# A change to a kernel

A Trainium2 kernel in raw Bass. Each change is traced through the code before it is run; then its result is given, and at the end why.

## The inputs

From the reference program:

~~~python
D_MODEL = 1024
BATCH = 1
SEQ = 1024
DEPTH = 1
DEC_BATCH = 8
DEC_SEQ = 1
PAST_LEN = 8192
PAGE_SIZE = 128
D_MIX = D_MODEL
C_A = D_MIX // 2
C_B = D_MIX - C_A
HEAD_A = 64
H_A = C_A // HEAD_A
LORA_DECAY = 32
LORA_AAA = 32
LORA_GATE = 96
N_SHIFT = 3 * C_A + LORA_DECAY + LORA_AAA + LORA_GATE
N_IN = N_SHIFT + 2 * C_B
SPLIT_A = (C_A, 2 * C_A, 3 * C_A, 3 * C_A + LORA_DECAY, 3 * C_A + LORA_DECAY + LORA_AAA)
CONV_W = 4
LRU_BLOCKS = 8
LRU_BW = C_B // LRU_BLOCKS
LRU_C = 8.0
N_GROUPS = 4
EXP_PER_GROUP = 4
N_EXPERTS = N_GROUPS * EXP_PER_GROUP
TOP_K = 2
D_EXPERT = 256
ALPHA = (2 * DEPTH) ** 0.25
BETA = (8 * DEPTH) ** -0.25
LN_EPS = 1e-5
GN_EPS = 64e-5
kernel_name = "hymba_rwkv7_rglru_hmoe_deepnorm_step"
~~~

The reference program's inputs, by name, type and shape:

~~~text
x_prompt: float32 [1, 1024, 1024]
x_sample: float32 [8, 1, 1024]
c_prompt: float32 [1, 1024]
c_sample: float32 [8, 1024]
state_wkv: float32 [1, 8, 8, 64, 64]
state_shift: float32 [1, 8, 1024]
state_conv: float32 [1, 8, 3, 512]
state_lru: float32 [1, 8, 512]
w_ada: float32 [1, 1024, 6144]
b_ada: float32 [1, 6144]
w_in: float32 [1, 1024, 2720]
mu_shift: float32 [1, 1696]
w0: float32 [1, 512]
w_decay_up: float32 [1, 32, 512]
a0: float32 [1, 512]
w_a_up: float32 [1, 32, 512]
w_g_up: float32 [1, 96, 512]
k_k: float32 [1, 512]
k_a: float32 [1, 512]
r_k: float32 [1, 8, 64]
lnx_gain: float32 [1, 512]
lnx_bias: float32 [1, 512]
conv_w: float32 [1, 4, 512]
conv_b: float32 [1, 512]
w_rgate: float32 [1, 8, 64, 64]
b_rgate: float32 [1, 512]
w_igate: float32 [1, 8, 64, 64]
b_igate: float32 [1, 512]
lru_lambda: float32 [1, 512]
w_out: float32 [1, 1024, 1024]
ln1_gain: float32 [1, 1024]
ln1_bias: float32 [1, 1024]
w_router_group: float32 [1, 1024, 4]
b_router_group: float32 [1, 4]
w_router_expert: float32 [1, 1024, 16]
b_router_expert: float32 [1, 16]
w_exp_gate: float32 [1, 16, 1024, 256]
w_exp_up: float32 [1, 16, 1024, 256]
w_exp_down: float32 [1, 16, 256, 1024]
ln2_gain: float32 [1, 1024]
ln2_bias: float32 [1, 1024]
~~~

## The kernel

This version passes the check below. Parts that the changes do not touch are left out, as marked.

~~~python
from contextlib import ExitStack
import numpy as np
import concourse.bass as bass
from concourse import mybir
ALU = mybir.AluOpType
ACT = mybir.ActivationFunctionType
F32 = mybir.dt.float32
I32 = mybir.dt.int32
U32 = mybir.dt.uint32
AX_X = mybir.AxisListType.X
P = 128
D_MODEL = 1024
KC = D_MODEL // P
SEQ = 1024
DEC = 8
NTOK = SEQ + DEC
NCOL = NTOK + DEC
NJ = 4
HEAD = 64
CHUNK = 64
HALF = 512
GRP = 256
PAD = 3
NEXP = 16
DEXP = 256
ALPHA = 2 ** 0.25
DECAY = float(np.exp(-0.5))
LN_EPS = 1e-5
GN_EPS = 64e-5
COLS = [(0, 348), (348, 348), (696, 344)]
NMOD = 2048
COLT = 32
# ... lines 33 to 38 stand in the diff
NPRM = 18
ARENA = 53000
class Signal:
    def __init__(self, ctx, nc, name):
        self.sem = ctx.enter_context(nc.semaphore(name))
        self.n = 0
    def on(self, ins, k=1):
        ins.then_inc(self.sem, k)
        self.n += k
def build(nc, x_all, c_t, shift_t, wkv0, conv0, lru0, state_conv, w_ada, b_ada, w_in, w_lo, prm, mu_lo,
          w_wa_up, w_g_up, w_rg, w_ig, w_out, ln_rows, w_rt, b_rt, w_gu, w_dn,
          y_all, wkvp_o, wkvs_o, shift_o, conv_o, convs_o, lru_o):
    lane_scr = nc.dram_tensor("lane_scr", (64, 1024), F32, kind="Internal").ap()
    q_scr = nc.dram_tensor("q_scr", (6, 32, P), F32, kind="Internal").ap()
    y_scr = nc.dram_tensor("y_scr", (32, P), F32, kind="Internal").ap()
    mod_scr = nc.dram_tensor("mod_scr", (4, 9, D_MODEL), F32, kind="Internal").ap()
    h2_scr = nc.dram_tensor("h2_scr", (NTOK, D_MODEL), F32, kind="Internal").ap()
    slot_scr = nc.dram_tensor("slot_scr", (STEPS * P, D_MODEL), F32, kind="Internal").ap()
    with ExitStack() as ctx:
        def sb(name, shape, stack=ctx):
            return stack.enter_context(nc.sbuf_tensor(name, shape, F32))
        def sem(name):
            return ctx.enter_context(nc.semaphore(name))
        ps = ctx.enter_context(nc.psum_tensor("ps", [P, 8, 512], F32))
        arena = ctx.enter_context(nc.sbuf_tensor("arena", [P, ARENA], F32))
        at = [0]
        def take(n):
            at[0] += n
            assert at[0] <= ARENA
            return arena[:, at[0] - n:at[0]]
        def v3(ap, a):
            return ap.rearrange("p (a b) -> p a b", a=a)
        hT = v3(take(KC * NCOL), KC)
        yT_at = at[0]
        yT = v3(take(KC * NTOK), KC)
        modT = v3(take(16 * 9), 16)
        ident = take(P)
        blk_ones = take(P)
        blk_mean = take(P)
        ones = take(P)
        mask_dt = v3(take(2 * P), 2)
        mask_ak = v3(take(2 * P), 2)
        before = take(P)
# ... lines 82 to 87 stand in the diff
        tok_id = take(9)
        valid = take(9)
        par = v3(take(NPRM * NJ), NPRM)
        der = v3(take(12 * NJ), 12)
        mu_wa = take(1)[0:64]
        mu_gd = take(1)[0:96]
        eps = take(2)
        S = v3(take(2 * HEAD), 2)
        sfin = v3(take(NJ * HEAD), NJ)
        ident_h = take(HEAD)
        into = v3(take(2 * 4 * HEAD), 2)
        lru_last = v3(take(NJ * 9), NJ)
        st = v3(take(12), 2)
        mv = take(2)
        sd = take(1)
        rs = take(1)
        knorm = take(16)
        gnorm = take(8)
        psm = take(3 * NJ * DEC).rearrange("p (q j b) -> p q j b", q=3, j=NJ)
        pgs = v3(take(NJ * DEC), NJ)
        pxs = v3(take(NJ * DEC), NJ)
        base = at[0]
        ld_const = sem("ld_const")
        ld_cs = sem("ld_cs")
        ld_prev = sem("ld_prev")
        ld_samp = sem("ld_samp")
        ld_ada0 = [sem(f"ld_ada0_{k}") for k in range(KC // 2)]
        ld_ada = [sem(f"ld_ada{i}") for i in range(2)]
# ... lines 116 to 164 left out
        wo_mm = sem("wo_mm")
        wo_out = sem("wo_out")
        n2_ready = sem("n2_ready")
        h2_ready = sem("h2_ready")
# ... lines 169 to 180 left out
        tiles_ready = sem("tiles_ready")
# ... lines 182 to 184 left out
        ld_gu = [sem(f"ld_gu{i}") for i in range(4)]
        ld_dn = sem("ld_dn")
# ... lines 187 to 204 left out
        chain_v = Signal(ctx, nc, "chain_v")
# ... lines 206 to 241 left out
                def take(n):
                    nonlocal o
                    o += n
                    return grpb[:, o - n:o]
# ... lines 246 to 269 left out
        yT_flat = arena[:, yT_at:yT_at + KC * NTOK]
        ada0 = ([yT_flat[:, NMOD * i:NMOD * (i + 1)] for i in range(4)] +
                [work[:, 5 * D_MODEL + NMOD * i:5 * D_MODEL + NMOD * (i + 1)] for i in range(2)] +
# ... lines 273 to 275 left out
        ada = [yT_flat[:, NTOK * (1 + 4 * i):NTOK * (1 + 4 * i) + NMOD] for i in range(2)]
        brow = v3(yT_flat[:, NTOK + NMOD:NTOK + NMOD + 1024], 2)
        mrow = v3(yT_flat[:, 5 * NTOK + NMOD:5 * NTOK + NMOD + 1024], 2)
        xn = ([work[:, D_MODEL * i:D_MODEL * (i + 1)] for i in range(5)] +
              [grpb[:, GB + D_MODEL * i:GB + D_MODEL * (i + 1)] for i in range(4)])
# ... lines 281 to 283 left out
        x1 = v3(take(9 * D_MODEL), 9)
        dn_at = at[0]
        rowb = [take(D_MODEL) for _ in range(3)]
        lnr = [take(D_MODEL) for _ in range(2)]
        rows_at = at[0]
        rows_s = v3(take(4 * D_MODEL), 4)
        rowb.append(take(D_MODEL))
        lnr += [take(D_MODEL) for _ in range(2)]
# ... lines 292 to 296 left out
        e12 = take(2 * 9 * NEXP).rearrange("p (a i e) -> p a i e", a=2, i=9)
        asg = v3(take(9 * NEXP), 9)
        rank = v3(take(9 * NEXP), 9)
        upto = take(9 * NEXP)
        gc = v3(take(18 * (NCT - 1)), 18)
        ntile, tend, tbase, tge = (take(NEXP) for _ in range(4))
        tcol = take(1)
        texp_f = take(NTILE)
        chg_f = take(NTILE)
        texp = take(NTILE).bitcast(I32)
        chg = take(NTILE).bitcast(I32)
        perm = take(STEPS).bitcast(U32)
        wrt = v3(take(KC * 20), KC)
        brt = take(20)
        late = at[0]
        xr2 = v3(take(2 * D_MODEL), 2)
        n2 = v3(take(2 * D_MODEL), 2)
        h2t = v3(take(KC * P), KC)
        wout = v3(arena[:, 0:KC * D_MODEL], KC)
        s_Sf = arena[:, rows_at:rows_at + 2048]
        s_S = s_Sf.rearrange("p (v k) -> p v k", v=32)
        s_T = arena[:, rows_at + 2048:rows_at + 4096].rearrange("p (v k) -> p v k", v=32)
        SN = NJ * DEC
        sq_ = [take(SN).rearrange("p (j b) -> p j b", j=NJ) for i in range(15)]
        (s_lam, s_a, s_kk, s_t, s_t1, s_g, s_bon, s_y, s_xc, s_tr, s_ti, s_t2, s_hs, s_gl, s_mu) = sq_
        s_vflat = take(6 * SN)
        s_vecs = s_vflat.rearrange("p (q j b) -> p q j b", q=6, j=NJ)
        s_qt = take(6 * P)[0:32]
        s_row = take(5 * HEAD).rearrange("p (q k) -> p q k", q=5)
        s_vr, s_sa, s_yr = (take(32) for _ in range(3))
        s_yrow = take(P)[0:32]
        s_conv = arena[:, KC * D_MODEL:KC * D_MODEL + 3 * SN].rearrange("p (j r b) -> p j r b", j=NJ, r=3)
        s_lru0 = arena[:, KC * D_MODEL + 3 * SN:KC * NCOL].rearrange("p (j b) -> p j b", j=NJ)
        at[0] = late
        ge = take(18 * (STEPS + 1)).rearrange("p (a i s) -> p a i s", a=2, i=9)
        wt = take(2 * 9 * STEPS).rearrange("p (a i s) -> p a i s", a=2, i=9)
# ... lines 333 to 339 stand in the diff
        exgu = [v3(t, KC) for t in exgu_f]
        exdn = [v3(t, 2) for t in exdn_f]
        xg = v3(take(2 * D_MODEL), 2)
        xgt = [v3(take(D_MODEL), KC) for _ in range(2)]
        sil = take(DEXP)
        hid = v3(take(2 * DEXP), 2)
        hidt = [v3(take(DEXP), 2) for _ in range(2)]
        ys = v3(take(2 * D_MODEL), 2)
        wdiag = ([xgt[n // 4].rearrange("p k t -> p (k t)")[:, 256 * (n % 4):256 * (n % 4) + 256] for n in range(8)] +
                 [sil])
        yg = [v3(arena[:, 2048 * b:2048 * (b + 1)], 2) for b in range(4)]
        fz = [arena[:, yT_at + D_MODEL * i:yT_at + D_MODEL * (i + 1)] for i in range(8)] + [xg[:, 0, :]]
        y_rs = take(2)
        block = ctx.enter_context(nc.Block())
        V, A, T, G = nc.vector, nc.scalar, nc.tensor, nc.gpsimd
        HV = {**h, **g_, **samp}
        YG = [(ld_yg[0], 0), (ld_yg[1], 0), (ld_xg[0], 16 * STEPS // 2), (ld_xg[1], 16 * STEPS // 2)]
        HT_DVE, HT_ACT = (0, 1, 3, 4, 6), (2, 5, 7)
        def pcol(q, j):
            return par[:, q, j:j + 1]
        D_W0, D_A0, D_OKA, D_RG, D_IG, D_ML, D_NML, D_TMP = range(8)
        def dcol(q, j):
            return der[:, q, j:j + 1]
        @block.sync
        def _(sp):
            sp.dma_start(cs, c_t).then_inc(ld_cs, 16)
            for i, (r0, rt) in enumerate(TILES):
                sp.dma_start(xn[i][0:rt], x_all[r0:r0 + rt, :]).then_inc(ld_x[(i + 1) // 2], 16)
# ... lines 368 to 370 left out
            sp.dma_start(hT[:, :, NTOK:NCOL], shift_t).then_inc(ld_prev, 16)
# ... lines 372 to 395 left out
                if j < NJ - 1:
                    load_win(5 * j + 5)
                    load_win(5 * j + 6)
                    load_win(5 * j + 7)
                sp.wait_ge(HV["solved"], 2 * j + 2)
                sp.dma_start(lane_scr, lanes).then_inc(p_in, 16)
                sp.wait_ge(p_in, 80 * j + 16)
                for b in range(4):
                    sp.dma_start(diag_block(pinv_flat, b), lane_block(b)).then_inc(p_in, 16)
                if j < NJ - 1:
                    load_win(5 * j + 8)
                    load_win(5 * j + 9)
            sp.wait_ge(win_mm, 3 * (5 * NJ + 2))
            sp.wait_ge(outs, 16 * 5)
            for k in range(KC):
                sp.dma_start(wout[:, k, :], w_out[k]).then_inc(ld_wout, 16)
            sp.wait_ge(HV["half_done"], 2 * NJ)
            sp.wait_ge(HV["y_out"], 4 * NJ)
            def load_x2(i):
                r0, rt = TILES[i]
                sp.dma_start(xr2[0:rt, i % 2, :], x_all[r0:r0 + rt, :]).then_inc(ld_x2[i % 2], 16)
            load_x2(0)
            load_x2(1)
            for n in range(4):
                sp.dma_start(lnr[n], ln_rows[n:n + 1, :].partition_broadcast(P)).then_inc(ld_late, 16)
            sp.dma_start(wrt, w_rt).then_inc(ld_late, 16)
            sp.dma_start(brt, b_rt.partition_broadcast(P)).then_inc(ld_late, 16)
            sp.wait_ge(*SAMP["s_gates"])
# ... lines 424 to 429 stand in the diff
                    load_x2(i + 2)
                if i == 6:
# ... lines 432 to 437 stand in the diff
                return [sp.value_load(texp[0:1, STEPS * c + s:STEPS * c + s + 1], min_val=0, max_val=NEXP - 1)
                        for c in range(NCT)]
# ... lines 440 to 467 stand in the diff
                for q in range(4):
                    if s < STEPS - 1:
                        sp.wait_ge(gu_mm, 4 * s + q + 1)
                        load_gu(q, ex_next, ch_next)
                    if s and q == 1:
                        sp.wait_ge(dn_mm, s)
                        load_dn(ex, ch)
                ex, ch = ex_next, ch_next
            for i, (r0, rt) in enumerate(TILES):
                sp.wait_ge(y_ready, i + 1)
                sp.dma_start(y_all[r0:r0 + rt, :], fz[i][0:rt]).then_inc(y_stored, 16)
            sp.wait_ge(y_stored, 16 * 9)
        @block.gpsimd
        def _(pool):
            def link(ins):
                chain_p.on(ins)
                pool.wait_ge(chain_p.sem, chain_p.n)
            def select(t, pattern, op, base, cm):
                link(G.affine_select(out=t, in_=t, compare_op=op, fill=0.0, base=base, pattern=pattern,
                                     channel_multiplier=cm))
            def same_block(t, size):
                v = t.rearrange("p (n c) -> p n c", c=size)
                select(v, [[-size, P // size], [0, size]], ALU.is_ge, 0, 1)
                select(v, [[size, P // size], [0, size]], ALU.is_ge, size - 1, -1)
            def earlier_block(t, size):
                v = t.rearrange("p (n c) -> p n c", c=size)
                select(v, [[size, P // size], [0, size]], ALU.is_gt, 0, -1)
            for t in (rg, ig):
                link(G.memset(t, 0.0))
            for n in range(2):
                for dst, src in ((rg, w_rg), (ig, w_ig)):
                    r0 = slice(64 * n, 64 * n + 64)
                    pool.dma_start(dst[r0, :, r0], src[:, r0, :].rearrange("j c d -> c j d")).then_inc(ld_samp, 16)
            link(G.memset(ones, 1.0))
            link(G.memset(eps[:, 1:2], GN_EPS))
            G.memset(eps[:, 0:1], LN_EPS).then_inc(consts_ready, 1)
            link(G.memset(ident, 1.0))
            G.affine_select(out=ident, in_=ident, compare_op=ALU.is_equal, fill=0.0, base=0, pattern=[[-1, P]],
                            channel_multiplier=1).then_inc(consts_ready, 1)
            for t in (blk_ones, mask_dt[:, 0], mask_dt[:, 1], mask_ak[:, 0], before, valid):
                link(G.memset(t, 1.0))
            link(G.memset(reset, 1.0))
            link(G.memset(reset.rearrange("p (c t) -> p c t", t=CHUNK)[:, :, 0:1], 0.0))
            for t in (pk, pr, pv, prec, pwa, pgd):
                link(G.memset(t[:, 0:PAD], 0.0))
            same_block(blk_ones, HEAD)
            same_block(mask_dt[:, 0], CHUNK)
            earlier_block(mask_dt[:, 0], 32)
            same_block(mask_dt[:, 1], CHUNK)
            select(mask_dt[:, 1], [[1, P]], ALU.is_ge, 0, -1)
            same_block(mask_ak[:, 0], CHUNK)
            select(mask_ak[:, 0], [[1, P]], ALU.is_gt, 0, -1)
            link(G.tensor_copy(mask_ak[:, 1], mask_dt[:, 1]))
            select(before, [[1, P]], ALU.is_gt, 0, -1)
            link(G.iota(iota_p, [[1, P]], base=-COLT, channel_multiplier=0, allow_small_or_imprecise_dtypes=True))
# ... lines 523 to 528 stand in the diff
            link(G.iota(tok_id, [[P, 9]], base=0, channel_multiplier=1, allow_small_or_imprecise_dtypes=True))
            link(G.iota(falling, [[-1, 4]], base=4, channel_multiplier=0, allow_small_or_imprecise_dtypes=True))
            select(valid[:, 8:9], [[1, 1]], ALU.is_ge, DEC - 1, -1)
            select(tok_id[:, 8:9], [[1, 1]], ALU.is_ge, DEC - 1, -1)
            G.tensor_scalar(blk_mean, blk_ones, 1.0 / HEAD, None, ALU.mult).then_inc(consts_ready, 1)
            pool.wait_ge(ht_dve, 10)
            pool.wait_ge(ht_act, 10)
            pool.dma_start(shift_o, hT[:, :, SEQ - 1:NTOK]).then_inc(outs, 16)
            pool.dma_start(convs_o, state_conv[:, 1:3, :]).then_inc(outs, 16)
            pool.wait_ge(ld_brow, 16 * 4)
            link(G.tensor_scalar(brow[0:64, 0, :], brow[0:64, 0, :], 1.0, None, ALU.add))
            link(G.tensor_scalar(brow[:, 1, :], brow[:, 1, :], 1.0, None, ALU.add))
            def mod_rows(r):
                pool.wait_ge(mod_out, r + 1)
                link(G.tensor_tensor(mrow[:, r, :], mrow[:, r, :], brow[:, r, :], ALU.add))
                for c in range(4):
                    n = ((0, 0, 2, 2), (1, 1, 3, 3))[r][c]
                    pool.dma_start(mod_scr[n, :, 512 * (c % 2):512 * (c % 2) + 512],
                                   mrow[32 * c:32 * c + 9, r, :]).then_inc(row_stored, 16)
            mod_rows(0)
            for j in range(NJ):
                pool.wait_ge(HV["bb_ready"], j + 1)
                link(G.memset(pinv_flat, 0.0))
                pool.wait_ge(win_out, 6 + 15 * j + 9)
                pool.dma_start(conv_o[j], prec[:, PAD + SEQ - 3:PAD + NTOK]).then_inc(outs, 16)
                pool.wait_ge(lane_in, 80 * (j + 1))
                m = lanes.rearrange("l (s t) -> l s t", t=32)
                select(m, [[-1, 32], [1, 32]], ALU.is_gt, 0, 0)
                G.memset(lanes[:, 0:1024:33], 1.0).then_inc(HV["solved"], 1)
# ... lines 558 to 571 left out
            for n, q in enumerate((0, 1, 2, 4, 5)):
                src = flat[q].rearrange("(r k) -> r k", k=HEAD).unsqueeze(1).to_broadcast([64, 2, HEAD])
                pool.dma_start(s_row[:, n, :], src).then_inc(HV["s_rows"], 16)
            pool.dma_start(s_vr, flat[3].rearrange("(r k) -> r k", k=32)).then_inc(HV["s_rows"], 16)
            def modulate(i):
                rt = TILES[i][1]
                src = [t[0:rt] for t in rowb] if i < 8 else [rows_s[0:rt, n, :] for n in range(4)]
# ... lines 579 to 583 left out
                link(G.tensor_tensor(n2[0:rt, i % 2, :], n2[0:rt, i % 2, :], src[1], ALU.mult))
                G.tensor_tensor(n2[0:rt, i % 2, :], n2[0:rt, i % 2, :], src[2], ALU.add).then_inc(h2_ready, 1)
# ... lines 586 to 602 left out
            def gather(s, b):
                pool.indirect_dma_start(xg[:, b, :], None, h2_scr,
                                        bass.IndirectOffsetOnAxis(perm[:, s:s + 1], 0)).then_inc(ld_xg[b], 16)
            for s in range(STEPS):
# ... lines 607 to 609 left out
            for b in range(2):
                pool.wait_ge(slot_stored[b], 16 * (STEPS // 2))
            def finish(i):
                rt = TILES[i][1]
                pool.wait_ge(y_normed, i + 1)
                G.tensor_tensor(fz[i][0:rt], fz[i][0:rt], lnr[3][0:rt], ALU.add).then_inc(y_ready, 1)
            for i, (r0, rt) in enumerate(TILES):
                if i >= 4:
                    pool.wait_ge(yg_used, i - 3)
                for a in range(2):
                    pool.indirect_dma_start(yg[i % 4][0:rt, a, :], None, slot_scr,
                                            bass.IndirectOffsetOnAxis(posu[0:rt, a, i:i + 1], 0)).then_inc(YG[i % 4][0], 16)
# ... lines 622 to 627 left out
        def _(pe):
# ... lines 629 to 687 left out
            for j in range(NJ):
                js = slice(P * j, P * j + P)
# ... lines 690 to 722 left out
                def diagonals(c):
                    if c == 0:
                        pe.wait_ge(HV["bb_ready"], j + 1)
                        for hf in range(2):
                            for n in range(4):
                                t_ = slice(P * n, P * n + P)
                                for hh in range(2):
                                    r = slice(HEAD * hh, HEAD * hh + HEAD)
# ... lines 731 to 756 left out
                for hf in range(2):
# ... lines 758 to 761 left out
                    def heads():
                        for hh in range(2):
                            for a in range(2):
                                yield hh, a, slice(HEAD * hh, HEAD * hh + HEAD)
# ... lines 766 to 775 left out
                    def toks(g, a):
                        return slice(grp[g].c0 + P * a, grp[g].c0 + P * a + P)
                    def grams(m, n, g, src):
                        q = grp[g]
                        for hh, a, r in heads():
                            mm = T.matmul(q.bank(2 * n + hh)[:, 256 * a:256 * a + 256], src[r, toks(g, a)],
# ... lines 782 to 792 left out
                    def turn(m, g):
# ... lines 794 to 797 left out
                        for a in range(2):
                            for b_, o, src in ((2, 0, AR0_[:, toks(g, a)]), (2, 256, Kh_[:, toks(g, a)]),
                                               (3, 0, pv[:, v0 + P * a:v0 + P * a + P]),
                                               (3, 256, Bh_[:, toks(g, a)])):
                                mm = T.transpose(q.bank(b_)[:, o + P * a:o + P * a + P], src, ident)
# ... lines 803 to 823 left out
                    for g in range(2):
# ... lines 825 to 830 left out
                        for c in range(2):
                            t_ = slice(HEAD * c, HEAD * c + HEAD)
# ... lines 833 to 844 left out
                    def state_step(g, n):
# ... lines 846 to 856 left out
                        for hh in range(2):
                            r = slice(HEAD * hh, HEAD * hh + HEAD)
                            mm = T.matmul(out[r], q.tt[r, n, :], S[r, n % 2, :], start=True, stop=True)
                        mm.then_inc(state_mm, 1)
                        for hh in range(2):
                            r = slice(HEAD * hh, HEAD * hh + HEAD)
# ... lines 863 to 905 left out
            for b_, lhs, rhs in ((4, wa_up[0:32], pwa[0:32]), (5, wa_up[32:64], pwa[32:64]), (6, g_up, pgd)):
                for j in range(NJ):
                    mm = T.matmul(bank[b_][:, DEC * j:DEC * j + DEC], lhs[:, P * j:P * j + P],
                                  rhs[:, PAD + SEQ:PAD + NTOK], start=True, stop=True)
# ... lines 910 to 918 left out
            def out_half(i, n):
# ... lines 920 to 925 left out
                mm.then_inc(wo_mm, 1)
            def turn_h2(i):
                r0, rt = TILES[i]
                pe.wait_ge(h2_ready, i + 1)
# ... lines 930 to 938 left out
            def route_h2(i):
                rt = TILES[i][1]
                pe.wait_ge(h2t_out, i + 1)
                for k in range(KC):
                    mm = T.matmul(ps[0:rt, 6, 20 * i:20 * i + 20], h2t[:, k, 0:rt], wrt[:, k, :],
# ... lines 944 to 965 left out
                    pe.wait_ge(*SAMP["s_sqr"])
                    T.matmul(bank[7][:, 0:SN], blk_mean, s_t.rearrange("p j b -> p (j b)"), start=True,
                             stop=True).then_inc(SAMP["s_var"][0], 1)
                if i == 8:
                    pe.wait_ge(*SAMP["s_done"])
                out_half(i, 0)
                if i > 1:
                    turn_h2(i - 2)
                out_half(i, 1)
                if i > 1:
                    route_h2(i - 2)
            for i in (7, 8):
                turn_h2(i)
                route_h2(i)
            pe.wait_ge(assigned, 1)
            by_expert = asg.rearrange("p i e -> p e i")
            T.matmul(bank[1][:, 0:9 * NEXP].rearrange("p (e i) -> p e i", e=NEXP), ones, by_expert, start=True, stop=True)
            T.matmul(bank[0][:, 0:9 * NEXP].rearrange("p (e i) -> p e i", e=NEXP), before, by_expert, start=True,
                     stop=True).then_inc(rank_mm, 1)
            pe.wait_ge(tile_col, 1)
            T.matmul(bank[3][0:1, 0:NTILE], tcol[0:NTILE], ident[0:NTILE, 0:NTILE], start=True,
                     stop=True).then_inc(tile_row, 1)
            for n in range(18):
                pe.wait_ge(hot_ready, n + 1)
                T.matmul(bank[2][:, 0:STEPS], uu[:, n % 9, :], wt[:, n // 9, n % 9, :], start=(n == 0),
                         stop=(n == 17)).then_inc(hot_used, 1)
            def turn_rows(s, b):
                for k in range(KC):
# ... lines 994 to 1000 stand in the diff
                        mm = T.matmul(ps[r_, 2 + b, :], xgt[b][:, k, r_], exgu[c][:, k, :], start=(k == 0),
                                      stop=(k == KC - 1))
                mm.then_inc(gu_mm, 1)
            def turn_hidden(s, b):
                for c in range(2):
# ... lines 1006 to 1012 stand in the diff
                            r_ = slice(COLT * c, COLT * c + COLT)
                            mm = T.matmul(ps[r_, 6 + n, :], hidt[b][:, q, r_], exdn[c][:, q, 512 * n:512 * n + 512],
                                          start=(q == 0), stop=(q == 1))
                mm.then_inc(dn_mm, 1)
            pe.wait_ge(route_ready, 1)
            pe.wait_ge(ld_xg[0], 16)
            turn_rows(0, 0)
            for s in range(STEPS):
                b = s % 2
                pe.wait_ge(xgt_out, s + 1)
                gate_up(s, b, 0)
                gate_up(s, b, 1)
                if s:
                    pe.wait_ge(hid_out, s)
                    turn_hidden(s - 1, 1 - b)
                if s < STEPS - 1:
                    pe.wait_ge(ld_xg[1 - b], 16 * ((s + 1) // 2) + 16)
                    turn_rows(s + 1, 1 - b)
                if s:
                    pe.wait_ge(hidt_out, s)
                    if s > 1:
                        pe.wait_ge(ys_out, s - 1)
                    down(s - 1, 1 - b)
                gate_up(s, b, 2)
                gate_up(s, b, 3)
            pe.wait_ge(hid_out, STEPS)
            turn_hidden(STEPS - 1, 1)
            pe.wait_ge(hidt_out, STEPS)
            pe.wait_ge(ys_out, STEPS - 1)
            down(STEPS - 1, 1)
# ... lines 1043 to 1053 left out
        def _(act):
            def link(ins):
                chain_a.on(ins)
                act.wait_ge(chain_a.sem, chain_a.n)
            for dst, src in ((par, prm), (mu_wa, mu_lo[0:64]), (mu_gd, mu_lo[64:160]), (wa_up, w_wa_up),
                             (g_up, w_g_up)):
                act.dma_start(dst, src).then_inc(ld_const, 16)
# ... lines 1061 to 1091 left out
            def chunk_out(n, c, dst, gate=None):
                c0, w = COLS[c]
                act.wait_ge(win_mm, 3 * n + c + 1)
                if gate is None:
                    A.activation(dst[:, PAD + c0:PAD + c0 + w], ps[0:dst.shape[0], c, 0:w], ACT.Copy).then_inc(win_out, 1)
                else:
                    if c == 2:
                        A.activation(pgs[:, gate, :], ps[:, c, SEQ - c0:NTOK - c0], ACT.Copy)
# ... lines 1100 to 1113 left out
            A.activation(pwa[0:32, PAD:PAD + NTOK], pwa[0:32, PAD:PAD + NTOK], ACT.Tanh).then_inc(lora_tanh, 1)
            A.activation(pgd[:, PAD:PAD + NTOK], pgd[:, PAD:PAD + NTOK], ACT.Tanh, scale=0.5).then_inc(lora_tanh, 1)
            act.wait_ge(params_ready, 1)
            for j in range(NJ):
# ... lines 1118 to 1163 left out
                for hf in range(2):
                    it = 2 * j + hf
                    eP = kept[hf][6]
                    def out(g, name, wait, dst, src):
                        act.wait_ge(HV[wait], 2 * it + g + 1)
                        A.activation(dst, src, ACT.Copy).then_inc(HV[name], 1)
# ... lines 1170 to 1197 left out
            def tile_act(dst, src, f, scale, bias):
                for j in range(NJ):
                    s_ = dcol(scale, j) if isinstance(scale, int) else scale
                    last = A.activation(dst[:, j, :], src(j), f, scale=s_, bias=dcol(bias, j))
# ... lines 1202 to 1220 left out
            def h2t_copy(i):
# ... lines 1222 to 1225 left out
                for n in range(2):
                    last = A.activation(h2t[:, 4 * n:4 * n + 4, 0:rt],
# ... lines 1228 to 1266 left out
            for s in range(1, STEPS):
                b = s % 2
                hidden_copy(s - 1, 1 - b)
                if s < STEPS - 1:
# ... lines 1271 to 1273 left out
            hidden_copy(STEPS - 1, 1)
            store(STEPS - 1, 1)
# ... lines 1276 to 1290 left out
        def _(dve):
            def link(ins):
                chain_v.on(ins)
                dve.wait_ge(chain_v.sem, chain_v.n)
# ... lines 1295 to 1297 left out
            def last_done():
                dve.wait_ge(chain_v.sem, chain_v.n)
# ... lines 1300 to 1302 left out
            TT, TS, STT = V.tensor_tensor, V.tensor_scalar, V.scalar_tensor_tensor
# ... lines 1304 to 1306 left out
            done(TS(csg[:, :, 0:9], csg[:, :, 0:9], 0.5, None, ALU.mult), silu_ready, 2)
            dve.wait_ge(ld_const, 16 * 9)
            dve.wait_ge(consts_ready, 1)
            link(TS(brow0[64:128], brow0[64:128], 1.0, None, ALU.add))
            for d_, q_, m_ in ((D_W0, W0, 0.5), (D_A0, A0, 0.5), (D_RG, B_RG, 0.5), (D_IG, B_IG, 0.5)):
                link(TS(der[:, d_, :], par[:, q_, :], m_, None, ALU.mult))
            link(TS(der[:, D_OKA, :], par[:, K_A, :], -1.0, 1.0, ALU.mult, ALU.add))
# ... lines 1314 to 1316 left out
            link(TS(der[:, D_ML, :], par[:, LAM, :], -1.0, 0.0, ALU.mult, ALU.max))
            link(TT(der[:, D_ML, :], der[:, D_ML, :], der[:, D_TMP, :], ALU.add))
            link(TS(der[:, D_ML, :], der[:, D_ML, :], 4.0, None, ALU.mult))
            done(TS(der[:, D_NML, :], der[:, D_ML, :], -1.0, None, ALU.mult), params_ready, 1)
            def moments(src, rt, s_, n):
                V.bn_stats(st[0:rt, 0, :], src[:, 0:512])
                link(V.bn_stats(st[0:rt, 1, :], src[:, 512:1024]))
# ... lines 1324 to 1329 left out
            for i, (r0, rt) in enumerate(TILES):
# ... lines 1331 to 1335 left out
                done(TS(x_, x_, mv[0:rt, 0:1], rs[0:rt], ALU.subtract, ALU.mult), xn_ready, i + 1)
# ... lines 1337 to 1346 left out
            for k in HT_DVE:
                TS(hT[:, k, 0:SEQ], hT[:, k, 0:SEQ], modT[:, 8 + k, 0:1], modT[:, k, 0:1], ALU.mult, ALU.add)
            hs_ = hT[:, :, SEQ:NTOK]
# ... lines 1350 to 1355 left out
            S0, S1 = PAD + SEQ, PAD + NTOK
# ... lines 1357 to 1365 left out
            done(TS(pgd[:, PAD:S1], pgd[:, PAD:S1], 0.5, 0.5, ALU.mult, ALU.add), lora_ready, 1)
            for j in range(NJ):
                def shift_tile(q, b_, mu, d0=tmp, d1=Y):
# ... lines 1369 to 1371 left out
                    last_done()
# ... lines 1373 to 1385 left out
                halves = [(2 * j + n + 1, slice(PAD + n * HALF, PAD + (n + 1) * HALF), *prep_bufs[n], *kept[n])
                          for n in range(2)]
                for n1, cols, sq, lam, cum, eN, aa, kk, AR0, AR1, bb, k2, Bh, Kh, eP, rkp in halves:
                    dve.wait_ge(HV["ta_ready"], n1)
                    lag(TS(lam, lam, -0.5 * DECAY, -0.5 * DECAY, ALU.mult, ALU.add))
                for n1, cols, sq, lam, cum, eN, aa, kk, AR0, AR1, bb, k2, Bh, Kh, eP, rkp in halves:
                    lag(V.tensor_tensor_scan(cum, reset, lam, 0.0, ALU.mult, ALU.add))
                for n1, cols, sq, lam, cum, eN, aa, kk, AR0, AR1, bb, k2, Bh, Kh, eP, rkp in halves:
                    lag(TS(aa, aa, 0.5, 0.5, ALU.mult, ALU.add))
                for n1, cols, sq, lam, cum, eN, aa, kk, AR0, AR1, bb, k2, Bh, Kh, eP, rkp in halves:
                    TT(lam, cum, lam, ALU.subtract).then_inc(HV["cum_ready"], 1)
                dve.wait_ge(HV["nrm_ready"], j + 1)
                link(TS(knorm, knorm, 1e-12, None, ALU.max))
                V.reciprocal(knorm, knorm).then_inc(HV["kinv_ready"], 1)
                for n1, cols, sq, lam, cum, eN, aa, kk, AR0, AR1, bb, k2, Bh, Kh, eP, rkp in halves:
                    lag(TS(sq, aa, pcol(K_A, j), dcol(D_OKA, j), ALU.mult, ALU.add))
                for n1, cols, sq, lam, cum, eN, aa, kk, AR0, AR1, bb, k2, Bh, Kh, eP, rkp in halves:
                    lag(TT(k2, pk[:, cols], sq, ALU.mult))
                dve.wait_ge(HV["k_turns"], 2 * j + 2)
                for n1, cols, sq, lam, cum, eN, aa, kk, AR0, AR1, bb, k2, Bh, Kh, eP, rkp in halves:
                    lag(STT(out=kk, in0=pk[:, cols], scalar=pcol(K_K, j), in1=ps[:, 4 + 2 * ((n1 - 1) % 2), :],
                            op0=ALU.mult, op1=ALU.mult))
                for n1, cols, sq, lam, cum, eN, aa, kk, AR0, AR1, bb, k2, Bh, Kh, eP, rkp in halves:
                    lag(TT(bb, kk, aa, ALU.mult))
                for n1, cols, sq, lam, cum, eN, aa, kk, AR0, AR1, bb, k2, Bh, Kh, eP, rkp in halves:
                    dve.wait_ge(HV["exp_ready"], n1)
                    lag(STT(out=AR0, in0=kk, scalar=-1.0, in1=lam, op0=ALU.mult, op1=ALU.mult))
                for n1, cols, sq, lam, cum, eN, aa, kk, AR0, AR1, bb, k2, Bh, Kh, eP, rkp in halves:
# ... lines 1414 to 1416 left out
                for n1, cols, sq, lam, cum, eN, aa, kk, AR0, AR1, bb, k2, Bh, Kh, eP, rkp in halves:
# ... lines 1418 to 1420 left out
                for n1, cols, sq, lam, cum, eN, aa, kk, AR0, AR1, bb, k2, Bh, Kh, eP, rkp in halves:
                    STT(out=rkp, in0=pr[:, cols], scalar=pcol(R_K, j), in1=k2, op0=ALU.mult,
                        op1=ALU.mult).then_inc(HV["rkp_ready"], 1)
                for n1, cols, sq, lam, cum, eN, aa, kk, AR0, AR1, bb, k2, Bh, Kh, eP, rkp in halves:
                    lag(TT(AR1, pr[:, cols], eP, ALU.mult))
                for n1, cols, sq, lam, cum, eN, aa, kk, AR0, AR1, bb, k2, Bh, Kh, eP, rkp in halves:
                    lag(TT(k2, k2, eN, ALU.mult))
                for n1, cols, sq, lam, cum, eN, aa, kk, AR0, AR1, bb, k2, Bh, Kh, eP, rkp in halves:
                    lag(TT(chunks(Kh), chunks(k2), ends(eP), ALU.mult))
                dve.wait_ge(win_out, 6 + 15 * j + 9)
                for n in range(2):
                    o = PAD + n * HALF
                    lag(TS(lru_bufs[n][0], prec[:, o - 3:o - 3 + HALF], pcol(CW0, j), pcol(C_BIAS, j), ALU.mult, ALU.add))
# ... lines 1434 to 1481 left out
                last_done()
# ... lines 1483 to 1490 left out
                for xc, tr, ti, t2, hs in lru_bufs:
                    lag(TS(ti, ti, 0.5, 0.5, ALU.mult, ALU.add))
# ... lines 1493 to 1497 left out
                last_done()
# ... lines 1499 to 1507 left out
                for hf in range(2):
# ... lines 1509 to 1553 left out
                    parts = [slice(GRP * g, GRP * g + GRP) for g in range(2)]
# ... lines 1555 to 1557 left out
                    for c_ in parts:
                        lag(TS(Y[:, c_], Y[:, c_], pcol(LNX_G, j), pcol(LNX_B, j), ALU.mult, ALU.add))
                    for c_ in parts:
                        lag(TT(Y[:, c_], Y[:, c_], rkp[:, c_], ALU.add))
                    last_done()
# ... lines 1563 to 1575 left out
            link(TS(s_lam, s_lam, -0.5 * DECAY, -0.5 * DECAY, ALU.mult, ALU.add))
            done(TS(s_a, s_a, 0.5, 0.5, ALU.mult, ALU.add), *SAMP["s_lam"])
            dve.wait_ge(*SAMP["s_nrm"])
            link(TS(s_t, s_t, 1e-12, None, ALU.max))
# ... lines 1580 to 1588 left out
            TS(s_vecs[:, 4], s_kk, -1.0, None, ALU.mult)
# ... lines 1590 to 1592 left out
            link(TS(s_ti, s_ti, 0.5, 0.5, ALU.mult, ALU.add))
            link(TT(s_ti, s_ti, s_xc, ALU.mult))
            link(TS(s_gl, s_t2, 1.0, None, ALU.add))
# ... lines 1596 to 1603 left out
            link(TT(yT[:, NJ:2 * NJ, SEQ:NTOK], s_hs, s_mu, ALU.mult))
# ... lines 1605 to 1629 left out
            def sample_out():
# ... lines 1631 to 1636 left out
                done(TT(yT[:, 0:NJ, SEQ:NTOK], s_y, s_g, ALU.mult), *SAMP["s_done"])
            dve.wait_ge(outs, 16 * 7)
            def norm(dst, src, rt, s_sd, n):
                dve.wait_ge(s_sd, n)
                link(V.reciprocal(rs[0:rt], sd[0:rt]))
                return TS(dst, src, mv[0:rt, 0:1], rs[0:rt], ALU.subtract, ALU.mult)
            dve.wait_ge(ld_late, 16 * 10)
            for i, (r0, rt) in enumerate(TILES):
# ... lines 1645 to 1650 left out
                dve.wait_ge(wo_mm, 2 * i + 2)
# ... lines 1652 to 1673 left out
            def first_of_max(o_, eq, left):
                link(TT(eq, eq, falling.unsqueeze(1).to_broadcast([P, 9, 4]), ALU.mult))
                link(V.tensor_reduce(left, eq, AX_X, ALU.max))
                link(TT(o_, eq, b4(left), ALU.is_equal))
# ... lines 1678 to 1684 left out
            link(TT(eq, gl, b4(gmax), ALU.is_equal))
# ... lines 1686 to 1690 left out
            link(TT(eq, el, b4(em), ALU.is_equal))
            first_of_max(f1, eq, left)
            link(TS(t4, f1, -1e30, None, ALU.mult))
            link(TT(el, el, t4, ALU.add))
            link(V.tensor_reduce(w1, el, AX_X, ALU.max))
            link(TT(eq, el, b4(w1), ALU.is_equal))
# ... lines 1697 to 1706 left out
            link(V.reciprocal(pg, gsum))
            dve.wait_ge(ex2_ready, 1)
            link(TS(w1, ee, 1.0, None, ALU.add))
            link(V.reciprocal(w1, w1))
            link(TT(w1, w1, pg, ALU.mult))
            link(TT(w2, w1, ee, ALU.mult))
            dve.wait_ge(rank_mm, 1)
            link(V.tensor_tensor_scan(upto, seg, ps[:, 1, 0:9 * NEXP], 0.0, ALU.mult, ALU.add))
            upto_e = upto.rearrange("p (e i) -> p e i", e=NEXP)
            link(TT(full, upto_e[:, :, 8:9].to_broadcast([P, NEXP, 33]), iota_t.unsqueeze(1).to_broadcast([P, NEXP, 33]),
                    ALU.is_gt))
            link(V.tensor_reduce(ntile, full, AX_X, ALU.add))
            link(V.tensor_tensor_scan(tend, ones[:, 0:NEXP], ntile, 0.0, ALU.mult, ALU.add))
            link(TS(tge, tend, tok_id[:, 0:1], None, ALU.is_le))
            V.tensor_reduce(tcol, tge, AX_X, ALU.add).then_inc(tile_col, 1)
            lag(TT(rank, upto_e.rearrange("p e i -> p i e"), ps[:, 0, 0:9 * NEXP].rearrange("p (e i) -> p i e", i=9),
                   ALU.add))
            lag(TT(tbase, tend, ntile, ALU.subtract))
            last_done()
            link(STT(out=rank, in0=tbase.unsqueeze(1).to_broadcast([P, 9, NEXP]), scalar=float(COLT), in1=rank,
                     op0=ALU.mult, op1=ALU.add))
            link(TT(e12, e12, rank.unsqueeze(1).to_broadcast([P, 2, 9, NEXP]), ALU.mult))
            link(V.tensor_reduce(v3(pos, 2), e12, AX_X, ALU.add))
            dve.wait_ge(tile_row, 1)
            link(TS(texp_f[0:1], ps[0:1, 3, 0:NTILE], float(NEXP - 1), None, ALU.min))
            lag(TT(gc, pos.unsqueeze(2).to_broadcast([P, 18, NCT - 1]), iota_c.unsqueeze(1).to_broadcast([P, 18, NCT - 1]),
                   ALU.is_ge))
            lag(TT(chg_f[0:1, 1:NTILE], texp_f[0:1, 1:NTILE], texp_f[0:1, 0:NTILE - 1], ALU.is_gt))
# ... lines 1735 to 1741 stand in the diff
            lag(V.tensor_reduce(v3(stepno, 2), ge, AX_X, ALU.add))
            lag(TT(wt, ge[:, :, :, 0:STEPS], ge[:, :, :, 1:STEPS + 1], ALU.subtract))
            lag(TT(cmp_, colno, stepno, ALU.subtract))
            lag(TT(wt, wt, tok_id.unsqueeze(1).unsqueeze(3).to_broadcast([P, 2, 9, STEPS]), ALU.mult))
            lag(STT(out=slot, in0=cmp_, scalar=float(COLT), in1=rem, op0=ALU.mult, op1=ALU.add))
            last_done()
            for n in range(18):
                if n >= 9:
                    dve.wait_ge(hot_used, n - 8)
                TS(uu[:, n % 9, :], iota_p, slot[:, n:n + 1], None, ALU.is_equal).then_inc(hot_ready, 1)
            link(STT(out=slot_f, in0=stepno, scalar=float(P), in1=slot, op0=ALU.mult, op1=ALU.add))
            link(TS(slot_f, slot_f, float(COLT - P), None, ALU.add))
            for b in range(2):
                dve.wait_ge(h2_stored[b], 16 * (5 - b))
            link(V.tensor_copy(posu, v3(slot_f, 2)))
            dve.wait_ge(hot_used, 18)
            done(V.tensor_copy(perm, ps[:, 2, 0:STEPS]), route_ready, 1)
            def dve_hid(s, b):
                dve.wait_ge(silu_out, s + 1)
                V.tensor_tensor(hid[:, b, :], sil, ps[:, 2 + b, DEXP:2 * DEXP], ALU.mult).then_inc(hid_out, 1)
            def dve_ys(s, b):
                dve.wait_ge(dn_mm, s + 1)
                if s > 1:
                    dve.wait_ge(slot_stored[b], 16 * (s // 2))
                V.tensor_copy(ys[:, b, :], ps[:, 6:8, :].rearrange("p b x -> p (b x)")).then_inc(ys_out, 1)
            dve_hid(0, 0)
            for s in range(1, STEPS):
                dve_ys(s - 1, 1 - s % 2)
                dve_hid(s, s % 2)
            dve_ys(STEPS - 1, 1)
# ... lines 1772 to 1777 left out
            for i, (r0, rt) in enumerate(TILES):
                gb = rowb[3][0:rt] if i < 8 else rows_s[0:rt, 3, :]
                z_ = fz[i][0:rt]
                parts = (slice(0, 512), slice(512, 1024))
# ... lines 1782 to 1789 left out
                last_done()
# ... lines 1791 to 1794 left out
def kernel(x_prompt, x_sample, c_prompt, c_sample, state_wkv, state_shift, state_conv, state_lru,
# ... lines 1796 to 1814 left out
    d = {
# ... lines 1816 to 1836 left out
        "w_out": np.asarray(w_out)[0].reshape(KC, P, D_MODEL),
# ... lines 1838 to 1840 left out
        "w_gu": np.stack([np.asarray(w_exp_gate)[0], np.asarray(w_exp_up)[0]], 1)
                  .reshape(NEXP, 2, KC, P, DEXP).transpose(0, 3, 2, 1, 4).reshape(NEXP, P, 4096),
        "w_dn": np.asarray(w_exp_down)[0].reshape(NEXP, 2, P, D_MODEL).transpose(0, 2, 1, 3).reshape(NEXP, P, 2048),
    }
    outs = {"y_all": (NTOK, D_MODEL), "wkvp_o": (NJ, P, HEAD), "wkvs_o": (P, 2048), "shift_o": (P, KC, 9),
# ... lines 1846 to 1860 left out
    shf = o["shift_o"].transpose(2, 1, 0).reshape(9, D_MODEL)
# ... lines 1862 to 1867 left out
~~~

## The check

Each version is built for the chip and then run in the instruction-level simulator with its race detector on. The run must end, and the outputs must be finite and agree with the reference within bounds. A version can fail by a data race, a semaphore race, a deadlock, NaN or inf, wrong values, a read of memory that it has not written, or a refusal by the build. The simulator fills memory that was never written with NaN and refuses most reads of bytes that still belong to an earlier tile.

## Change 1, to the kernel above

~~~diff
--- before.py
+++ after.py
@@ -33,6 +33,7 @@
 NCT = 4
 STEPS = 20
 NTILE = NCT * STEPS
+FIRST = [int(STEPS * c / (NTOK * 2 / NEXP / COLT + 0.5)) for c in range(NCT)]
 TILES = [(i * P, P) for i in range(SEQ // P)] + [(SEQ, DEC)]
 (MU_R, MU_K, MU_V, W0, A0, K_K, K_A, R_K, LNX_G, LNX_B, CW0, CW1, CW2, CW3, C_BIAS, B_RG, B_IG,
  LAM) = range(18)
@@ -82,6 +83,7 @@
         iota_p = take(P)
         iota_t = take(33)
         iota_c = take(NCT - 1)
+        first_c = take(NCT)
         seg = take(9 * NEXP)
         falling = take(4)
         diff_s = take(DEC)
@@ -333,7 +335,7 @@
         pick = take(9 * NEXP)
         uu = v3(take(9 * P), 9)
         assert at[0] <= late + 2 * D_MODEL
-        full = v3(arena[:, 0:NEXP * 33], NEXP)
+        full = v3(h2t.rearrange("p k t -> p (k t)")[:, 0:NEXP * 33], NEXP)
         at[0] = late
         exgu_f = [arena[:, 4096 * c:4096 * (c + 1)] for c in range(NCT)]
         exdn_f = [arena[:, dn_at + 2048 * c:dn_at + 2048 * (c + 1)] for c in range(NCT)]
@@ -424,6 +426,23 @@
             sp.wait_ge(row_stored, 16 * 8)
             for n in range(4):
                 sp.dma_start(rowb[n], mod_scr[n, 0:1, :].partition_broadcast(P)).then_inc(ld_late, 16)
+            def expert_at(ex, c):
+                return slice(ex[c], ex[c] + 1) if isinstance(ex[c], int) else bass.ds(ex[c], 1)
+            def load_gu(h, ex, ch):
+                cols = slice(D_MODEL * h, D_MODEL * h + D_MODEL)
+                for c in range(NCT):
+                    src = w_gu[expert_at(ex, c)].rearrange("a p n -> (a p) n")[:, cols]
+                    if ch is None:
+                        sp.dma_start(exgu_f[c][:, cols], src).then_inc(ld_gu[h], 16)
+                    else:
+                        sp.dma_start(exgu_f[c][:, cols], src, cond=ch[c]).then_inc(ld_gu[h], 16)
+            def load_dn(ex, ch):
+                for c in range(NCT):
+                    src = w_dn[expert_at(ex, c)].rearrange("a p n -> (a p) n")
+                    if ch is None:
+                        sp.dma_start(exdn_f[c], src).then_inc(ld_dn, 16)
+                    else:
+                        sp.dma_start(exdn_f[c], src, cond=ch[c]).then_inc(ld_dn, 16)
             for i, (r0, rt) in enumerate(TILES):
                 if i + 2 < 9:
                     sp.wait_ge(var_ready, 9 + 2 * i + 1)
@@ -432,6 +451,10 @@
                     sp.wait_ge(outs, 16 * 8)
                     sp.wait_ge(ld_late, 16 * 10)
                     sp.dma_start(rows_s[0:DEC], mod_scr[:, 1:9, :].rearrange("n b c -> b n c")).then_inc(ld_late, 16)
+                if i == 8:
+                    sp.wait_ge(wo_mm, 18)
+                    for q in range(4):
+                        load_gu(q, FIRST, None)
                 sp.wait_ge(h2_ready, i + 1)
                 sp.dma_start(h2_scr[r0:r0 + rt, :], n2[0:rt, i % 2, :]).then_inc(h2_stored[i % 2], 16)
             def expert(s):
@@ -440,28 +463,14 @@
             def changed(s):
                 return [sp.value_load(chg[0:1, STEPS * c + s:STEPS * c + s + 1], min_val=0, max_val=1)
                         for c in range(NCT)]
-            def load_gu(h, ex, ch):
-                cols = slice(D_MODEL * h, D_MODEL * h + D_MODEL)
-                for c in range(NCT):
-                    src = w_gu[bass.ds(ex[c], 1)].rearrange("a p n -> (a p) n")[:, cols]
-                    if ch is None:
-                        sp.dma_start(exgu_f[c][:, cols], src).then_inc(ld_gu[h], 16)
-                    else:
-                        sp.dma_start(exgu_f[c][:, cols], src, cond=ch[c]).then_inc(ld_gu[h], 16)
-            def load_dn(ex, ch):
-                for c in range(NCT):
-                    src = w_dn[bass.ds(ex[c], 1)].rearrange("a p n -> (a p) n")
-                    if ch is None:
-                        sp.dma_start(exdn_f[c], src).then_inc(ld_dn, 16)
-                    else:
-                        sp.dma_start(exdn_f[c], src, cond=ch[c]).then_inc(ld_dn, 16)
-            sp.wait_ge(wo_mm, 18)
-            sp.wait_ge(h2_ready, 9)
+            load_dn(FIRST, None)
             sp.wait_ge(tiles_ready, 1)
-            ex, ch = expert(0), None
+            ex, ch = expert(0), changed(0)
             for q in range(4):
-                load_gu(q, ex, None)
-            load_dn(ex, None)
+                sp.wait_ge(ld_gu[q], 16 * NCT)
+                load_gu(q, ex, ch)
+            sp.wait_ge(ld_dn, 16 * NCT)
+            load_dn(ex, ch)
             for s in range(STEPS):
                 if s < STEPS - 1:
                     ex_next, ch_next = expert(s + 1), changed(s + 1)
@@ -523,6 +532,8 @@
             link(G.iota(iota_t, [[COLT, 33]], base=0, channel_multiplier=0, allow_small_or_imprecise_dtypes=True))
             link(G.iota(iota_c, [[COLT * STEPS, NCT - 1]], base=COLT * STEPS, channel_multiplier=0,
                         allow_small_or_imprecise_dtypes=True))
+            for c in range(NCT):
+                link(G.memset(first_c[:, c:c + 1], float(FIRST[c])))
             link(G.memset(seg, 1.0))
             link(G.memset(seg[:, 0:9 * NEXP:9], 0.0))
             link(G.tensor_scalar(before, before, -1.0, None, ALU.add))
@@ -994,7 +1005,7 @@
                     mm = T.transpose(ps[:, k // 4, P * (k % 4):P * (k % 4) + P], xg[:, b, P * k:P * k + P], ident)
                 mm.then_inc(xg_turned, 1)
             def gate_up(s, b, q):
-                pe.wait_ge(ld_gu[q], 16 * NCT * s + 16 * NCT)
+                pe.wait_ge(ld_gu[q], 16 * NCT * s + 2 * 16 * NCT)
                 for k in (2 * q, 2 * q + 1):
                     for c in range(NCT):
                         r_ = slice(COLT * c, COLT * c + COLT)
@@ -1006,7 +1017,7 @@
                     mm = T.transpose(ps[:, 4 + b, P * c:P * c + P], hid[:, b, P * c:P * c + P], ident)
                 mm.then_inc(hid_turned, 1)
             def down(s, b):
-                pe.wait_ge(ld_dn, 16 * NCT * s + 16 * NCT)
+                pe.wait_ge(ld_dn, 16 * NCT * s + 2 * 16 * NCT)
                 for n in range(2):
                     for q in range(2):
                         for c in range(NCT):
@@ -1735,7 +1746,10 @@
             lag(V.tensor_reduce(colno, gc, AX_X, ALU.add))
             lag(V.tensor_copy(texp[0:1], texp_f[0:1]))
             lag(STT(out=rem, in0=colno, scalar=float(-COLT * STEPS), in1=pos, op0=ALU.mult, op1=ALU.add))
-            V.tensor_copy(chg[0:1, 1:NTILE], chg_f[0:1, 1:NTILE]).then_inc(tiles_ready, 1)
+            last_done()
+            link(TT(chg_f[0:1, 0:NTILE:STEPS], texp_f[0:1, 0:NTILE:STEPS], first_c[0:1], ALU.is_equal))
+            link(TS(chg_f[0:1, 0:NTILE:STEPS], chg_f[0:1, 0:NTILE:STEPS], -1.0, 1.0, ALU.mult, ALU.add))
+            V.tensor_copy(chg[0:1], chg_f[0:1]).then_inc(tiles_ready, 1)
             last_done()
             r4 = rem.rearrange("p (a i) -> p a i", a=2).unsqueeze(3).to_broadcast([P, 2, 9, STEPS + 1])
             link(TT(ge, r4, iota_t[:, 0:STEPS + 1].unsqueeze(1).unsqueeze(1).to_broadcast([P, 2, 9, STEPS + 1]), ALU.is_ge))
~~~

### Trace

1. The hunks in order.
   - `FIRST` is a new constant list.
   - `first_c = take(NCT)` adds four fp32 columns per partition.
   - `full` moves from arena 0:528 into `h2t`.
   - `expert_at`, `load_gu` and `load_dn` are defined earlier on SP and accept ints.
   - At i == 8 SP waits `wo_mm` 18 and issues 16 unconditional `load_gu` DMAs into `exgu_f`.
   - After the tile loop come `load_dn(FIRST, None)`, `tiles_ready`, waits on the preloads, and conditional reloads.
   - Pool adds four memsets.
   - PE waits on `ld_gu` and `ld_dn` grow by 64.
   - DVE computes `chg_f` at indices 0, 20, 40 and 60, and copies all 80 to `chg`.

2. Constants. 1032*2/16/32 + 0.5 = 4.53125, and 0, 20, 40, 60 divided by it give 0, 4.41, 8.83, 13.24. `FIRST` is [0, 4, 8, 13], all Python ints below 16. `NTOK`, `NEXP` and `COLT` stand above the line. `w_gu[slice(4,5)]` is [1,128,4096], which rearranges to [128,4096]. Its `cols` slice of 1024 matches `exgu_f[c][:, cols]`. `w_dn` gives [128,2048], matching `exdn_f[c]`.

3. Space. Growth is 16 bytes per partition inside a fixed arena. The total cannot be formed because several takes are left out. The printed assert on `late` covers 378+360+144+1152 = 2034 <= 2048 and does not depend on `first_c`.

4. Does `full` in `h2t` meet another user? `h2t` is late+4096 to late+5120, and `full` takes 528 columns, late+4096 to 4624. `n2`, still being stored to `h2_scr`, ends at late+4096. `ge`, `wt`, `pick` and `uu` end at late+2034. The last readers of `h2t` are the `route_h2(8)` matmuls, which precede the `rank_mm` matmuls on PE. The Trainium skill's TensorE page states that matmuls start and complete in program order. DVE writes `full` only after `dve.wait_ge(rank_mm, 1)`. The ACT writes of `h2t` are ordered by `pe.wait_ge(h2t_out, i + 1)` before that.

5. The later aliases of `full` are `sil` (late+4096 to 4352) and `hid` (4352 to 4864). `full` is read by the `tensor_reduce` into `ntile`, which is linked. `sil` is written after a gate_up, and PE enters those only past `pe.wait_ge(route_ready, 1)`, which DVE signals much later. `hid` is DVE's own and waits `silu_out`. No overlap in time remains.

6. Early `exgu` loads cover arena 0:16384, i.e. `hT` (0:8320) with `wout` in 0:8192, and `yT` from 8320. Who still uses it once `wo_mm` is 18? `out_half` increments once per half, so 9*2 = 18 means every read of `wout` and `yT` is over. `s_conv` and `s_lru0` at 8192:8320 feed the sample path, whose results in `yT` precede `s_done`, and PE waits on that before `out_half(8, 0)`. `shift_o` read `hT`, and SP waited `outs` before loading `wout`. `full`, the one later printed user, has left. `yg` and `fz` come after `slot_stored`. The aliases in the omitted lines cannot be judged.

7. Can the new wait at i == 8 block? SP has passed `h2_ready` 8 and issued stores 0 to 7, and `load_x2(8)` went out at i = 6. PE's `out_half(8, 1)` needs `turn_h2(6)`, hence `h2_ready` 7, and `s_done`. None of these needs SP's store 8. The `n2` slot of tile 8 was last stored at i = 6, already issued. `rows_s` was also requested at i = 6. The wait is met.

8. Early `exdn` loads cover dn_at to dn_at+8192: `rowb[0..2]`, `lnr[0..1]`, and `rows_s` rows 0 to 2. `rows_s[3]` begins exactly at +8192, and `rowb[3]`, `lnr[2]` and `lnr[3]` lie beyond, so the final phase keeps its inputs. The load follows `sp.wait_ge(h2_ready, 9)` in the loop. `h2_ready` 9 comes with Pool's last read of `src[2]`, after the linked `src[1]` op. The gate and first-norm reads of tile 8 belong to computing the value that n2 is normalised from. The exact DVE lines 1652 to 1673 are left out. The removed `tiles_ready` guard was wider, but the dependence through `n2` supplies the order for the visible data flow.

9. Removed waits. `wo_mm` 18 is now at i == 8. `h2_ready` 9 is the loop's own wait. `tiles_ready` still stands before `expert(0)` and `changed(0)`.

10. Semaphore counts. Preload: each `ld_gu[q]` gets 4*16 = 64. SP waits 64, then issues four conditional loads, making 128. The preload has therefore fully landed before anything rewrites the same bytes, and no two batches are mixed in that wait. PE at s = 0 waits 128. For s = 1 SP loads after `gu_mm` reaches q+1, making 192 = 64+128. For s = 10 the total is 768 = 640+128. For s = 19 it is 1344 = 1216+128. `ld_dn`: 64, wait, 128 for down(0). The load at s = 1 follows `dn_mm` 1 and makes 192, which down(1) awaits. The load at s = 19 makes 1344, matching down(19).

11. Does a skipped conditional DMA still count? The previous totals also counted skipped ones as 16 each, with PE waiting on 64 per step, so the totals only shift by one unconditional batch.

12. `first_c`: Pool memsets write all four columns, each linked, before Pool gets to any `h2_ready`. PE waits `h2_ready` 9 before `rank_mm`, and DVE reads `first_c` after `rank_mm`. The write is ordered through that path although DVE's printed `consts_ready` wait is only 1.

13. DVE values. `chg_f[0:1, 0:80:20]` has 4 elements, the same as `first_c[0:1]`. All operands are fp32 in SBUF on partition 0, so quadrants agree. `last_done()` stands before the `is_equal`, completing the lagged `chg_f[1:80]` write, the `texp` copy and `rem`. `is_equal` gives 1 on a match, and *-1+1 turns it into 0. The integers are exact in fp32. Index 0, never written before, is now written, so the full copy of 80 reads no NaN. Indices 20, 40 and 60 lose their old is_gt value, but `changed(s + 1)` for s+1 = 1 to 19 never reads them. Both new ops are linked, so the copy that raises `tiles_ready` reads finished data.

14. Resulting weights. Where chg is 0 the preload already holds expert `FIRST[c]` = texp, otherwise it is reloaded. Step 1 compares texp[20c+1] with texp[20c], and the buffer holds the latter either way.

15. Registers: now `ex`, `ch`, `ex_next`, `ch_next` are 16 at s = 0, equal to the number already live at s = 1.

16. Weighing. No printed line yields a fault. The riskiest new access is the preload into arena 0:16384 and the dn area before routing ends. `sp.wait_ge(wo_mm, 18)`, the loop's `h2_ready` 9 and the move of `full` close it. The residual risk is an alias or late read in omitted lines. The forecast is that the version passes.

Verdict before the run: it passes the check (chance of passing: 87 in 100).

### Result

The version passed the check. It also gave the right result on a Trainium2 chip.

## Why change 1 passed

A near version failed with a data race:

~~~text
RaceCondition: Single-core race (core 0)
WRITE(arena) without proper synchronization with prior op WRITE(arena) that updates ld_gu0 to 16, but this WRITE only waited on ld_gu0 >= 0. The prior op is SDMA packets on HWDGE queue of SP (qSPDynamicHW) engines 0,1,2,3,4,5,6,7,8,9,10,11,12,13,14,15 (#136 on engine 0).
Prior Instruction I-260 :  SP DMACopy wait:S[wo_mm]>=18 out=[dt.float32@arena_set:[[53000, 128], [1, 1024]]] in=[dt.float32@in_w_gu_set:[[4096, 128], [1, 1024]]] queue=qSPDynamicHW mode=Copy oob_is_err=True cce_op=AluOpType.bypass single_packet=False ant_dge_precooked=True  update:S[ld_gu0]+=16
[cut]
~~~

From that version to this one:

~~~diff
--- before.py
+++ after.py
@@ -336,5 +336,5 @@
         uu = v3(take(9 * P), 9)
         assert at[0] <= late + 2 * D_MODEL
-        full = v3(arena[:, 0:NEXP * 33], NEXP)
+        full = v3(h2t.rearrange("p k t -> p (k t)")[:, 0:NEXP * 33], NEXP)
         at[0] = late
         exgu_f = [arena[:, 4096 * c:4096 * (c + 1)] for c in range(NCT)]
~~~

The easiest place to break is arena columns 0:1024. SP now issues `load_gu(q, FIRST, None)` after `wo_mm` 18, while routing is still to come. DVE later writes `full`, which is 16*33 = 528 columns.

In the near version `full` was `arena[:, 0:NEXP * 33]`, inside `exgu_f[0]`. The message names the prior write: the SP DMA behind `S[wo_mm]>=18` that adds 16 to `ld_gu0`, 1024 columns wide. The second write waited only for `ld_gu0 >= 0`. It is not named; likely it is DVE's `TT(full, ...)`, since only the placing of `full` differs. Before this change the loads waited for `tiles_ready`, raised after DVE had finished with `full`.

Here `full` occupies the first 528 columns of `h2t`, outside every preload. The last `h2t` readers, the `route_h2(8)` matmuls, precede the `rank_mm` matmul on PE, and DVE writes `full` after `dve.wait_ge(rank_mm, 1)`. A skill page states that matmuls complete in program order. The later users `sil` and `hid` wait behind `route_ready`.

The deciding rule, from the message and a skill page: a DMA's write is ordered for an engine that waits on its completion semaphore, directly or through another wait, and an engine that is not ordered behind it may not write the same bytes, unless the load itself waited until that write had finished. The code meets it by keeping the buffers apart.

The trace in hindsight. The forecast was right. Step 4, with steps 5 and 6, decided it: `full` leaves the early-loaded columns, and its new place is free from `rank_mm` until `sil` and `hid` are written. Recounted: `h2t` at late+4096, `full` to late+4624; `exdn_f` ends 8192 columns past `dn_at`, where `rows_s[3]` begins; `ld_gu` reaches 21*64 = 1344, as PE's last wait asks. Steps 6 and 8 rested partly on left-out lines for other aliases and for the late readers of `rowb` and `rows_s`; the pass settles these for the checker, and the chip gave the right result. Step 11 took the counting of skipped conditional DMAs from the earlier totals; the finished run agrees.

To carry over. When a weight preload is moved ahead of a phase, list every scratch view that the phase writes inside the preload's address range. Either the view must move, and its new place be checked against earlier readers and later writers, or the load must wait until the phase has finished with the view.
